# A change to a kernel

A Trainium2 kernel in raw Bass. Each change is traced through the code before it is run; then its result is given, and at the end why.

## The inputs

From the reference program:

~~~python
D_MODEL = 1024
BATCH = 1
SEQ = 1024
DEPTH = 1
SSM_EXPAND = 2
SSM_D_INNER = SSM_EXPAND * D_MODEL
SSM_HEAD_DIM = 64
SSM_HEADS = SSM_D_INNER // SSM_HEAD_DIM
SSM_GROUPS = 8
SSM_STATE = 128
SSM_CONV = 4
SSM_CHUNK = 256
SSM_XBC = SSM_D_INNER + 2 * SSM_GROUPS * SSM_STATE
SC_WIDTH = D_MODEL
SC_CONV = 3
D_IN_PROJ = SSM_D_INNER + SSM_XBC + SSM_HEADS + 4 * SC_WIDTH
SPLIT_Z = SSM_D_INNER
SPLIT_XBC = SPLIT_Z + SSM_XBC
SPLIT_DT = SPLIT_XBC + SSM_HEADS
SPLIT_SCB = SPLIT_DT + SC_WIDTH
SPLIT_SCC = SPLIT_SCB + SC_WIDTH
SPLIT_SCX = SPLIT_SCC + SC_WIDTH
N_BRANCH = 2
DN_ALPHA = (2 * DEPTH) ** 0.25
DN_BETA = (8 * DEPTH) ** -0.25
LN_EPS = 1e-5
RMS_EPS = 1e-5
DT_MIN = 1e-3
DT_MAX = 1e-1
kernel_name = "hybrid_ssd_shortconv_gated_merge"
_drawn_inputs = setup_inputs
def setup_inputs(seed: int = 0) -> dict:
    key = jax.random.key(seed)
    ks = jax.random.split(key, 20)
    f32 = jnp.float32
    nrm = lambda k, shape, sc: jax.random.normal(k, shape, f32) * sc
    u_dt = jax.random.uniform(ks[7], (DEPTH, SSM_HEADS), f32)
    dt0 = jnp.exp(u_dt * (math.log(DT_MAX) - math.log(DT_MIN)) + math.log(DT_MIN))
    dt_bias = dt0 + jnp.log(-jnp.expm1(-dt0))
    return {
        "x": nrm(ks[0], (BATCH, SEQ, D_MODEL), 1.0),
        "c": nrm(ks[1], (BATCH, D_MODEL), 1.0),
        "w_mod": nrm(ks[2], (DEPTH, D_MODEL, 3 * D_MODEL), 0.5 * D_MODEL ** -0.5),
        "b_mod": nrm(ks[3], (DEPTH, 3 * D_MODEL), 0.01),
        "w_in": nrm(ks[4], (DEPTH, D_MODEL, D_IN_PROJ), D_MODEL ** -0.5),
        "conv_ssm_w": nrm(ks[5], (DEPTH, SSM_CONV, SSM_XBC), SSM_CONV ** -0.5),
        "conv_ssm_b": nrm(ks[6], (DEPTH, SSM_XBC), 0.01),
        "dt_bias": dt_bias,
        "a_log": jnp.log(jax.random.uniform(ks[8], (DEPTH, SSM_HEADS), f32, 1.0, 16.0)),
        "d_skip": 1.0 + nrm(ks[9], (DEPTH, SSM_HEADS), 0.1),
        "ssm_norm_w": 1.0 + nrm(ks[10], (DEPTH, SSM_D_INNER), 0.1),
        "conv_sc_w": nrm(ks[11], (DEPTH, SC_CONV, SC_WIDTH), SC_CONV ** -0.5),
        "w_branch_a": nrm(ks[12], (DEPTH, SSM_D_INNER, D_MODEL), DN_BETA * SSM_D_INNER ** -0.5),
        "w_branch_b": nrm(ks[13], (DEPTH, SC_WIDTH, D_MODEL), DN_BETA * SC_WIDTH ** -0.5),
        "w_gate": nrm(ks[14], (DEPTH, D_MODEL, N_BRANCH * D_MODEL), D_MODEL ** -0.5),
        "b_gate": nrm(ks[15], (DEPTH, N_BRANCH * D_MODEL), 0.01),
        "w_out": nrm(ks[16], (DEPTH, D_MODEL, D_MODEL), DN_BETA * D_MODEL ** -0.5),
        "ln_g": 1.0 + nrm(ks[17], (DEPTH, D_MODEL), 0.1),
        "ln_b": nrm(ks[18], (DEPTH, D_MODEL), 0.01),
    }
def setup_inputs(seed=0):
    import zlib
    import numpy as np
    out = dict(_drawn_inputs(seed))
    spreads = {}
    factors = {'b_mod': 8.0,
     'conv_ssm_b': 8.0,
     'd_skip': 8.0,
     'ssm_norm_w': 6.386,
     'b_gate': 30.065,
     'ln_b': 5.848}
    for name, (base, spread) in spreads.items():
        noise = np.random.default_rng([zlib.crc32(name.encode()), seed]).standard_normal(out[name].shape)
        drawn = base * np.exp(spread * noise) if base else spread * noise
        out[name] = __import__('jax').numpy.asarray(drawn.astype(out[name].dtype))
    for name, factor in factors.items():
        out[name] = (out[name] * factor).astype(out[name].dtype)
    return out
~~~

## The kernel

This version passes the check below. Parts that the changes do not touch are left out, as marked.

~~~python
import concourse.bass as bass
from concourse import mybir
F32 = mybir.dt.float32
F32R = mybir.dt.float32r
ALU = mybir.AluOpType
ACT = mybir.ActivationFunctionType
P = 128
SEQ = 1024
D = 1024
KT = D // P
TT = SEQ // P
HALF = 512
INNER = 2 * D
GROUPS = 8
GW = INNER // GROUPS
HEADS = 32
HPG = HEADS // GROUPS
HD = 64
XB_COL = INNER
B_COL = XB_COL + INNER
C_COL = B_COL + GROUPS * P
DT_COL = C_COL + GROUPS * P
SCB_COL = DT_COL + HEADS
SCC_COL = SCB_COL + D
SCX_COL = SCC_COL + D
SCG_COL = SCX_COL + D
LN_EPS = 1e-5
RMS_EPS = 1e-5
ALPHA = 2.0 ** 0.25
CONV_B = 128
SC_W = CONV_B + 32
B_MOD = SC_W + 24
B_GATE = B_MOD + 24
NORM_W = B_GATE + 16
C_VEC = NORM_W + 16
N_PAR = C_VEC + 8
U_C, U_C2, U_DT, U_B0 = 0, 32, 48, 49
U_B = U_B0 + 6
U_D0 = U_B + 8 * 7
U_TAIL = U_D0 + 1
U_D = U_TAIL + 1
U_E = U_D + 8
Q_C = 16
Q_C2 = Q_C + 64
Q_DT = Q_C2 + 32
Q_B0 = Q_DT + 2
Q_B = Q_B0 + 16
Q_D0 = Q_B + 32 * 7
Q_TAIL = Q_D0 + 2
Q_D = Q_TAIL + 14
Q_END = Q_D + 16
T_B0 = 5
T_B = T_B0 + 6
T_TAIL = T_B + 10 * 7
P_B = 2
FIN = 9
class Lin:
    def __init__(self, c, k=0, i=None):
        self.c, self.k, self.i = c, k, i
    def __add__(self, o):
        return Lin(self.c + o, self.k, self.i)
    def __mul__(self, o):
        return Lin(self.c * o, self.k * o, self.i)
    def over(self, d):
        assert self.k % d == 0
        return Lin(self.c // d, self.k // d, self.i)
    def mod(self, d):
        assert self.k % d == 0
        return self.c % d
    def val(self):
        return self.c if self.k == 0 else self.i * self.k + self.c
def at(v):
    return v if isinstance(v, Lin) else Lin(v)
def wait(eng, sem, value):
    v = at(value)
    if v.k == 0 and v.c <= 0:
        return
    eng.wait_ge(sem, v.val())
def run(eng, body, first, stop, step=1, peel=0):
    for n in range(first, first + peel * step, step):
        body(Lin(n))
    lo = first + peel * step
    count = (stop - lo) // step
    with eng.Fori(0, count) as i:
        body(Lin(lo, step, i))
def build(nc, x, c, w_mod, b_mod, w_in, conv_ssm_w, conv_ssm_b, dt_bias, a_log, d_skip,
          ssm_norm_w, conv_sc_w, w_branch_a, w_branch_b, w_gate, b_gate, w_out, ln_g, ln_b,
          spill, acum_dram, out):
    base = [1152]
    def place(name, shape, dt=F32, offset=None):
        size = 4
        for n in shape[1:]:
            size *= n
        size = (size + 31) // 32 * 32
        where = base[0] if offset is None else offset
        if offset is None:
            base[0] += size
        return nc.alloc_sbuf_tensor_at(name, shape, dt, offset=where)
    K = 1024
# ... lines 100 to 110 left out
    ones = place("ones", [P, P])
    par = place("par", [P, N_PAR])
    conv_half = place("conv_half", [P, 160])
    sc_half = place("sc_half", [P, 24])
    gate_half = place("gate_half", [P, 16])
    gate_slot = place("gate_slot", [P, 2])
    ac_g = place("ac_g", [P, TT, HPG])
    dt_g = place("dt_g", [P, TT, HPG])
    te_g = place("te_g", [P, TT, HPG])
    d_g = place("d_g", [P, HPG])
    nw_g = place("nw_g", [P, 2])
    shift = place("shift", [P, 8])
    scale1 = place("scale1", [P, 8])
    gate_col = place("gate_col", [P, 8])
    eps = place("eps", [P, 2])
    stats = place("stats", [P, 4, 2, 6])
    aggr = place("aggr", [P, 4, 2])
    rstd = place("rstd", [P, 4])
    neg_mean = place("neg_mean", [P, 4])
    d_row = place("d_row", [P, HEADS])
    dtb_row = place("dtb_row", [P, HEADS])
    exp_a = place("exp_a", [P, HEADS])
    dt_t = place("dt_t", [P, TT, HEADS])
    decay_in = place("decay_in", [P, TT, HEADS])
    to_end = place("to_end", [P, TT, HEADS])
    chunk_decay = place("chunk_decay", [P, TT, HEADS])
    acum = place("acum", [P, TT, HEADS])
    sq_sum = place("sq_sum", [P, TT])
    y_rstd = place("y_rstd", [P, TT])
    stats_e = place("stats_e", [P, 2, 6])
    aggr_e = place("aggr_e", [P, 2])
    rstd_e = place("rstd_e", [P, 1])
    r0 = base[0]
    def in_r(name, shape, kb, dt=F32):
        return place(name, shape, dt, offset=r0 + int(kb * K))
    xt = place("xt", [P, TT, D], F32, offset=a32)
    wm = in_r("wm", [P, KT, 2048], 0)
# ... lines 148 to 150 left out
    wg = place("wg", [P, KT, 1024], F32, offset=a32)
# ... lines 152 to 204 left out
    dense = [nc.alloc_psum_tensor(f"dense{k}", [P, 512], F32) for k in range(4)]
    tb = [nc.alloc_psum_tensor(f"tb{k}", [P, 512], F32) for k in range(2)]
    pb = nc.alloc_psum_tensor("pb", [P, 512], F32)
    yb = nc.alloc_psum_tensor("yb", [P, 512], F32)
    banks8 = dense + tb + [pb, yb]
    S = nc.alloc_semaphore
    x_in = [S("x_in0"), S("x_in1")]
    wm_in = [S(f"wm_in{k}") for k in range(4)]
# ... lines 213 to 228 left out
    ln_s = S("ln_steps")
    ln_sqrt = S("ln_sqrt")
    mod_filled = S("mod_filled")
    mod_s = S("mod_steps")
# ... lines 233 to 240 left out
    xn_s = S("x_normed")
    wsum_s = S("weighted_row_steps")
# ... lines 243 to 264 left out
    def x_fill(q):
        return q // 8 * 4 + q % 4, q // 4 % 2
    def bank_of(q):
        return at(q).mod(4)
    def t_bank(k):
        return at(k).mod(2)
    def use_of(q):
        return at(q).over(4) if at(q).k else Lin(at(q).c // 4)
    def w_cols(w, col, width=P):
        v = at(col)
        cols = w[:, v.c:v.c + width] if v.k == 0 else w[:, bass.ds(nc.sync.snap(v.val()), width)]
        return cols.rearrange("(k p) f -> p k f", p=P)
    def w_rows(w, row_tile):
        v = at(row_tile) * P
        return w[v.c:v.c + P, :] if v.k == 0 else w[bass.ds(nc.sync.snap(v.val()), P), :]
    def col(t, j, n=1):
        v = at(j)
        return t[:, v.c:v.c + n] if v.k == 0 else t[:, bass.ds(v.val(), n)]
    def heads_of(t, ck, g):
        v = at(g) * HPG
        return t[:, ck, v.c:v.c + HPG] if v.k == 0 else t[:, ck, bass.ds(v.val(), HPG)]
    def head_col(t, ck, g, h):
        v = at(g) * HPG + h
        return t[:, ck, v.c:v.c + 1] if v.k == 0 else t[:, ck, bass.ds(v.val(), 1)]
    def tile_of(t, f):
        v = at(f)
        return t[:, v.c, :] if v.k == 0 else t[:, bass.ds(v.val(), 1), :].rearrange("p a n -> p (a n)")
    win, wmod, wgate = w_in[0], w_mod[0], w_gate[0]
    wa, wb, wout = w_branch_a[0], w_branch_b[0], w_out[0]
    def units_b(g):
        if at(g).k == 0 and at(g).c == 0:
            return Lin(U_B0), Lin(Q_B0), Lin(T_B0)
        g1 = at(g) + (-1)
        return g1 * 8 + U_B, g1 * 32 + Q_B, g1 * 10 + T_B
    def u_lo_tile(engine, ops, q):
        kt, t = x_fill(q)
        h = slice(HALF * t, HALF * (t + 1))
        engine.wait_ge(uhi_s, q + 1)
        ops.tensor_tensor(u_lo[:, kt, h], uf[:, q % 2, :], u_hi[:, kt, h], ALU.subtract).then_inc(ulo_s[q // 8], 1)
    with nc.Block() as block:
        @block.sync
        def _(sp):
            def load(n, src):
                n = at(n)
                wait(sp, lo_done, n + (-1))
                dst = raw[:, n.mod(2), :]
                if len(src.shape) == 3:
                    dst = dst.rearrange("p (k f) -> p k f", k=KT)
                sp.dma_start(dst, src).then_inc(w_in_s[n.mod(2)], 16)
# ... lines 314 to 327 left out
            for dst, src in ((dtb_row, dt_bias), (alog_row, a_log), (d_row, d_skip)):
                sp.dma_start(dst[:], src.partition_broadcast(P).rearrange("p a d -> p (a d)")).then_inc(heads_in, 16)
            for k in (0, 2, 1, 3):
                sp.dma_start(wm[:, :, 512 * k:512 * (k + 1)],
                             w_cols(wmod, 512 * k, 512)).then_inc(wm_in[k], 16)
            def sc_units(b):
                for j, start in enumerate((SCC_COL, SCX_COL, SCG_COL, SCB_COL)):
                    load(b * 4 + U_C + j, w_cols(win, b * P + start))
                    if b.k == 0 and j == 3:
                        sp.wait_ge(filled, 16)
                        sp.dma_start(wg[:], w_cols(wmod, 2048, 1024)).then_inc(wg_in, 16)
            run(sp, sc_units, 0, 8, peel=1)
            def c2_units(f):
                for j in range(2):
                    load(f * 2 + U_C2 + 2 * j, w_cols(wgate, f * P + D + j * P))
                    load(f * 2 + U_C2 + 2 * j + 1, w_cols(wb, f * P + j * P))
# ... lines 344 to 393 left out
        def _(act):
            nc_act = nc.scalar
            def split_hi(n, done):
                n = at(n)
                wait(act, w_in_s[n.mod(2)], (n.over(2) if n.k else Lin(n.c // 2)) * 16 + 16)
                wait(act, filled, done)
                nc_act.copy(w_hi[:, n.mod(4), :], raw[:, n.mod(2), :]).then_inc(hi_done, 1)
            act.wait_ge(t_filled, 1)
            nc_act.copy(par[:], tb[0][:, 0:N_PAR]).then_inc(t_free, 1)
            act.wait_ge(consts, 6)
            for t in range(2):
                act.wait_ge(ln_s, 14 * t + 12)
                nc_act.activation(rstd[:], aggr[:, :, 1], ACT.Sqrt, bias=eps[:, 0:1]).then_inc(ln_sqrt, 1)
                act.wait_ge(ln_s, 14 * t + 14)
                for j in range(4):
                    xr_ = xt[:, 4 * t + j, :]
                    nc_act.activation(xr_, xr_, ACT.Identity, bias=neg_mean[:, j:j + 1]).then_inc(xn_s, 1)
                for j in range(4):
                    xr_ = xt[:, 4 * t + j, :]
                    act.wait_ge(xn_s, 8 * t + j + 1)
                    nc_act.mul(xr_, xr_, rstd[:, j:j + 1]).then_inc(xn_s, 1)
            for q in range(16):
                kt, t = x_fill(q)
                act.wait_ge(filled, q + 1)
                if q % 8 == 0:
                    act.wait_ge(mod_s, q // 4 + 2)
                if q >= 2:
                    act.wait_ge(ulo_s[(q - 2) // 8], (q - 2) % 8 + 1)
                nc_act.activation(uf[:, q % 2, :], dense[q % 4][:], ACT.Identity, bias=shift[:, kt:kt + 1],
                                  scale=scale1[:, kt:kt + 1]).then_inc(evac[q % 4], 1)
                act.wait_ge(evac[q % 4], q // 4 + 1)
                nc_act.copy(u_hi[:, kt, HALF * t:HALF * (t + 1)], uf[:, q % 2, :]).then_inc(uhi_s, 1)
                if q in (7, 11):
                    split_hi(q // 4 - 1, 0)
            for n in (2, 3):
                split_hi(n, 0)
            act.wait_ge(heads_in, 48)
            nc_act.activation(exp_a[:], alog_row[:], ACT.Exp).then_inc(dta, 1)
            def sc_block(b):
                n, q = b * 4 + U_C, b * 8 + Q_C
                for t in range(2):
                    if t == 0 and b.k == 0:
                        act.wait_ge(ulo_s[1], 8)
                    elif t == 0:
                        wait(act, sc_s, b * 6)
                    wait(act, filled, q + t + 1)
                    nc_act.copy(cv[:, HALF * t:HALF * (t + 1)],
                                dense[bank_of(q + t)][:]).then_inc(evac[bank_of(q + t)], 1)
                split_hi(n + 4, q + 2)
                split_hi(n + 5, q + 4)
                for t in range(2):
                    wait(act, filled, q + 4 + t + 1)
                    nc_act.activation(sg[:, HALF * t:HALF * (t + 1)], dense[bank_of(q + 4 + t)][:],
                                      ACT.Tanh, scale=0.5).then_inc(sc_tanh, 1)
                split_hi(n + 6, q + 6)
                split_hi(n + 7, q + 8)
            run(act, sc_block, 0, 8, peel=1)
            def store_mb(f, j):
                q = f * 4 + Q_C2 + 2
                for t in range(2):
                    wait(act, evac[bank_of(q + t)], use_of(q + t) + 1)
                dst = spill[f.c] if f.k == 0 else spill[bass.ds(f.val(), 1)].rearrange("a p n -> (a p) n")
                act.dma_start(dst, mb[:, j, :]).then_inc(stored[j], 16)
            def c2_pair(f):
                for j in range(2):
                    n, q = f * 2 + U_C2 + 2 * j, f * 4 + Q_C2 + 4 * j
                    if j == 0:
                        wait(act, gslot_s, f.over(2) + 1 if f.k else 1)
                    if j or f.k:
                        store_mb(f + (j - 1), 1 - j)
                    for t in range(2):
                        if j == 0 and t == 0 and f.k == 0:
                            act.wait_ge(sc_s, 48)
                        wait(act, filled, q + t + 1)
                        wait(act, evac[bank_of(q + t + 2)], use_of(q + t + 2))
                        nc_act.activation(tgb[:, HALF * t:HALF * (t + 1)], dense[bank_of(q + t)][:],
                                          ACT.Tanh, scale=0.5, bias=gate_slot[:, j:j + 1]
                                          ).then_inc(evac[bank_of(q + t)], 1)
                    split_hi(n + 4, q + 2)
                    split_hi(n + 5, q + 4)
# ... lines 474 to 480 left out
            def dt_acts():
                act.wait_ge(dts, 1)
                nc_act.activation(dtv[2][:], dtv[1][:], ACT.Exp, scale=-1.0).then_inc(dta, 1)
                act.wait_ge(dts, 2)
                nc_act.activation(dtv[4][:], dtv[3][:], ACT.Ln).then_inc(dta, 1)
            def decay_acts():
                act.wait_ge(t_filled, 3)
                flat = "p c h -> p (c h)"
                nc_act.activation(decay_in[:].rearrange(flat), tb[0][:, 0:256], ACT.Exp).then_inc(dta, 1)
                nc_act.activation(to_end[:].rearrange(flat), tb[0][:, 256:512], ACT.Exp).then_inc(dta, 1)
                nc_act.copy(acum[:].rearrange(flat), tb[0][:, 0:256]).then_inc(t_free, 1)
                for k in range(2):
                    act.wait_ge(t_filled, 4 + k)
                    nc_act.copy(acum_t[:, HALF * k:HALF * (k + 1)], tb[(3 + k) % 2][0:32, :]).then_inc(t_free, 1)
                act.wait_ge(t_free, 5)
                act.dma_start(acum_dram, acum_t[:]).then_inc(acum_stored, 16)
                act.wait_ge(p_filled, 2)
                nc_act.activation(chunk_decay[:].rearrange(flat), pb[:, 0:256], ACT.Exp).then_inc(p_free, 1)
            def group(g):
                first = g.k == 0
# ... lines 501 to 503 left out
                def load_acb(g, cp):
                    v = at(g) * HPG
                    rows_ = slice(v.c, v.c + HPG) if v.k == 0 else bass.ds(nc.scalar.snap(v.val()), HPG)
                    src = acum_dram[rows_, 2 * P * cp:2 * P * (cp + 1)].partition_broadcast(P)
                    wait(act, exp_ready, g * 40 + 10 * (cp - 1))
                    act.dma_start(acb[:, cp % 2, :, :], src).then_inc(acb_in[cp % 2], 16)
                def evac_half(u, t):
                    q = q0 + 2 * u + t
                    if t == 0:
                        wait(act, conv_s, conv0 + (5 * u - 1))
                    wait(act, filled, q + 1)
                    nc_act.copy(cin[:, 3 + HALF * t:3 + HALF * (t + 1)],
                                dense[bank_of(q)][:]).then_inc(evac[bank_of(q)], 1)
                def tanh(u):
                    src = (bf, cf, xf[0], xf[1])[u]
                    wait(act, conv_s, conv0 + (5 * u + 4))
                    nc_act.activation(th[:], src[:], ACT.Tanh).then_inc(conv_tanh, 1)
                def y_hi_part():
                    k = tt[0]
                    if k == 0:
                        wait(act, nw_s, g)
                    t, j = k // 2, k % 2
                    wait(act, t_filled, t0 + k + 1)
                    nc_act.activation(y_hi[:, j, HALF * t:HALF * (t + 1)], tb[t_bank(t0 + k)][:], ACT.Copy,
                                      scale=nw_g[:, j:j + 1]).then_inc(yhi_s, 1)
                    tt[0] += 1
# ... lines 530 to 572 left out
                def square(ck):
                    wait(act, comb_s, (item + (ck + 1)) * 4)
                    if ck:
                        wait(act, sq_s, item + ck)
                    nc_act.activation(sqj[:], y[:, ck, :], ACT.Square,
                                      accum_out=sq_sum[:, ck:ck + 1]).then_inc(sq_s, 1)
                def decay(ck):
                    if ck % 2 == 0:
                        wait(act, acb_in[ck // 2 % 2], g * 32 + 16 * (ck // 4 + 1))
                    wait(act, ssd_s, (item + (ck - 1)) * 3)
                    for h in range(HPG):
                        nc_act.activation(exp_s[:, ck % 2, h, :], acb[:, ck // 2 % 2, h, P * (ck % 2):P * (ck % 2 + 1)],
                                          ACT.Relu, scale=-1.0, bias=ac_g[:, ck, h:h + 1]).then_inc(exp_ready, 1)
                    wait(act, exp_ready, (item + ck) * 5 + 4)
                    nc_act.activation(exp_s[:, ck % 2, :, :], exp_s[:, ck % 2, :, :], ACT.Exp,
                                      scale=-1.0).then_inc(exp_ready, 1)
                    if ck in (1, 3):
                        load_acb(g, ck // 2 + 2)
# ... lines 591 to 610 left out
            def gate_tanh(f):
                q = Q_D + 2 * f if f else Q_D0
                for t in range(2):
                    act.wait_ge(filled, q + t + 1)
                    if t == 0 and f >= 2:
                        act.wait_ge(mix_s, 3 * f - 5)
                    nc_act.activation(tga[:, f % 2, HALF * t:HALF * (t + 1)], dense[(q + t) % 4][:], ACT.Tanh,
                                      scale=0.5, bias=gate_half[:, f:f + 1]).then_inc(evac[(q + t) % 4], 1)
# ... lines 619 to 646 left out
            for t in range(TT):
                act.wait_ge(fin_s, FIN * t + 6)
                nc_act.activation(rstd_e[:], aggr_e[:, 1:2], ACT.Sqrt, bias=eps[:, 0:1]).then_inc(fin_sqrt, 1)
        @block.gpsimd
        def _(pool):
            g_ = nc.gpsimd
            g_.memset(ones[:], 1.0).then_inc(consts, 1)
            g_.memset(eps[:, 0:1], LN_EPS).then_inc(consts, 1)
            g_.memset(eps[:, 1:2], 4 * RMS_EPS).then_inc(consts, 1)
            pool.wait_ge(consts, 3)
            g_.affine_select(out=ident[:], in_=ones[:], compare_op=ALU.is_equal, fill=0.0, base=0,
# ... lines 658 to 660 left out
            g_.affine_select(out=strict[:], in_=ones[:], compare_op=ALU.is_gt, fill=0.0, base=0,
                             pattern=[[-1, P]], channel_multiplier=1).then_inc(consts, 1)
            def split_lo(n, dst=None):
                n = at(n)
                wait(pool, hi_done, n + 1)
                hi = w_hi[:, n.mod(4), :] if dst is None else wo[dst][0]
                lo = w_lo[:, n.mod(4), :] if dst is None else wo[dst][1]
                g_.tensor_tensor(lo, raw[:, n.mod(2), :], hi, ALU.subtract).then_inc(lo_done, 1)
            def four(n):
                for j in range(4):
                    split_lo(n + j)
# ... lines 672 to 685 left out
            def group(g):
# ... lines 687 to 693 left out
                for ck in range(TT):
# ... lines 695 to 699 left out
                    x4 = xs[:, ck, :].rearrange("p (h d) -> p h d", h=HPG)
                    def weigh(dst, w, n=1):
                        g_.tensor_tensor(dst[:, ck % 2, :].rearrange("p (h d) -> p h d", h=HPG), x4,
                                         w.unsqueeze(2).broadcast_to([P, HPG, HD]), ALU.mult).then_inc(xw_s, n)
# ... lines 704 to 710 left out
                split_lo(n0 + e)
                split_lo(n0 + e + 1)
            run(pool, group, 0, GROUPS, peel=1)
            for n in range(U_D0 + 4, U_E):
                split_lo(n)
            for k in range(KT):
                split_lo(U_E + k, dst=k)
        @block.vector
        def _(dve):
            v = nc.vector
            for t in range(2):
                dve.wait_ge(x_in[t], 16)
                for j in range(4):
                    for k in range(2):
                        v.bn_stats(stats[:, j, k, :], xt[:, 4 * t + j, 512 * k:512 * (k + 1)]).then_inc(ln_s, 1)
                if t:
                    dve.wait_ge(xn_s, 8)
                for j in range(4):
                    dve.wait_ge(ln_s, 14 * t + 8)
                    v.bn_aggr(aggr[:, j, :], stats[:, j, :, :].rearrange("p a b -> p (a b)")).then_inc(ln_s, 1)
                dve.wait_ge(ln_s, 14 * t + 12)
                v.tensor_scalar(neg_mean[:], aggr[:, :, 0], -1.0, None, ALU.mult).then_inc(ln_s, 1)
                dve.wait_ge(ln_sqrt, t + 1)
                v.reciprocal(rstd[:], rstd[:]).then_inc(ln_s, 1)
            dve.wait_ge(t_free, 1)
            v.tensor_scalar(conv_half[:], par[:, 0:160], 0.5, None, ALU.mult).then_inc(par_ready, 1)
            v.tensor_scalar(sc_half[:], par[:, SC_W:SC_W + 24], 0.5, None, ALU.mult).then_inc(par_ready, 1)
            v.tensor_scalar(gate_half[:], par[:, B_GATE:B_GATE + 16], 0.5, None, ALU.mult).then_inc(par_ready, 1)
            def weighted_rows(w, cols, done):
                acc = w[:, 0, cols]
                v.tensor_scalar(acc, acc, par[:, C_VEC:C_VEC + 1], None, ALU.mult).then_inc(wsum_s, 1)
                for k in range(1, KT):
                    dve.wait_ge(wsum_s, done + k)
                    v.scalar_tensor_tensor(out=acc, in0=w[:, k, cols], scalar=par[:, C_VEC + k:C_VEC + k + 1],
                                           in1=acc, op0=ALU.mult, op1=ALU.add).then_inc(wsum_s, 1)
            for i, k in enumerate((0, 2, 1, 3)):
                dve.wait_ge(wm_in[k], 16)
                weighted_rows(wm, slice(512 * k, 512 * (k + 1)), KT * i)
                if i % 2 == 0:
                    continue
                k = i // 2
                h = slice(4 * k, 4 * k + 4)
                bank = (pb, yb)[k]
                dve.wait_ge(mod_filled, k + 1)
                v.tensor_tensor(shift[:, h], bank[:, 0:4], par[:, B_MOD + 4 * k:B_MOD + 4 * k + 4],
                                ALU.add).then_inc(mod_s, 1)
                v.scalar_tensor_tensor(out=scale1[:, h], in0=bank[:, 4:8], scalar=1.0,
                                       in1=par[:, B_MOD + 8 + 4 * k:B_MOD + 12 + 4 * k],
                                       op0=ALU.add, op1=ALU.add).then_inc(mod_s, 1)
            for q in range(8, 16):
                u_lo_tile(dve, v, q)
            def sc_block(b):
                q = b * 8 + Q_C
                if b.k == 0:
                    dve.wait_ge(consts, 7)
                    dve.wait_ge(par_ready, 3)
                for t in range(2):
                    wait(dve, evac[bank_of(q + t)], use_of(q + t) + 1)
                    wait(dve, filled, q + 2 + t + 1)
                    v.tensor_tensor(prod[:, 2 + HALF * t:2 + HALF * (t + 1)], cv[:, HALF * t:HALF * (t + 1)],
                                    dense[bank_of(q + 2 + t)][:], ALU.mult).then_inc(evac[bank_of(q + 2 + t)], 1)
                for t in range(2):
                    wait(dve, evac[bank_of(q + 2 + t)], use_of(q + 2 + t) + 1)
                v.tensor_scalar(cv[:], prod[:, 2:2 + SEQ], col(sc_half, b + 16), None, ALU.mult).then_inc(sc_s, 1)
                for k in (1, 0):
                    wait(dve, sc_s, b * 6 + (2 - k))
                    v.scalar_tensor_tensor(out=cv[:], in0=prod[:, k:k + SEQ], scalar=col(sc_half, b + 8 * k),
                                           in1=cv[:], op0=ALU.mult, op1=ALU.add).then_inc(sc_s, 1)
                for t in range(2):
                    h = slice(HALF * t, HALF * (t + 1))
                    wait(dve, sc_tanh, b * 2 + (t + 1))
                    v.scalar_tensor_tensor(out=sg[:, h], in0=sg[:, h], scalar=1.0, in1=dense[bank_of(q + 4 + t)][:],
                                           op0=ALU.add, op1=ALU.mult).then_inc(evac[bank_of(q + 4 + t)], 1)
                for t in range(2):
                    h = slice(HALF * t, HALF * (t + 1))
                    wait(dve, evac[bank_of(q + 4 + t)], use_of(q + 4 + t) + 1)
                    wait(dve, filled, q + 6 + t + 1)
                    v.tensor_tensor(sg[:, h], sg[:, h], dense[bank_of(q + 6 + t)][:],
                                    ALU.mult).then_inc(evac[bank_of(q + 6 + t)], 1)
                for t in range(2):
                    wait(dve, evac[bank_of(q + 6 + t)], use_of(q + 6 + t) + 1)
                wait(dve, sc_s, b * 6 + 3)
                v.tensor_tensor(cv[:], cv[:], sg[:], ALU.mult).then_inc(sc_s, 1)
                wait(dve, sc_s, b * 6 + 4)
                v.tensor_scalar(tile_of(hb_hi, b), cv[:], 1.0, None, ALU.mult).then_inc(sc_s, 1)
                wait(dve, sc_s, b * 6 + 5)
                v.tensor_tensor(tile_of(hb_lo, b), cv[:], tile_of(hb_hi, b), ALU.subtract).then_inc(sc_s, 1)
            run(dve, sc_block, 0, 8, peel=1)
            dve.wait_ge(wg_in, 16)
            weighted_rows(wg, slice(0, D), 4 * KT)
            def c2_pair(f):
                v.tensor_scalar(gate_slot[:], col(gate_half, f + 8, 2), 1.0, None, ALU.mult).then_inc(gslot_s, 1)
                for j in range(2):
                    q = f * 4 + Q_C2 + 4 * j
                    if f.k:
                        wait(dve, stored[j], (f.over(2)) * 16)
                    for t in range(2):
                        h = slice(HALF * t, HALF * (t + 1))
                        wait(dve, evac[bank_of(q + t)], use_of(q + t) + 1)
                        wait(dve, filled, q + 2 + t + 1)
                        v.scalar_tensor_tensor(out=mb[:, j, h], in0=tgb[:, h], scalar=1.0,
                                               in1=dense[bank_of(q + 2 + t)][:], op0=ALU.add,
                                               op1=ALU.mult).then_inc(evac[bank_of(q + 2 + t)], 1)
            run(dve, c2_pair, 0, 8, step=2, peel=1)
            dve.wait_ge(p_filled, 1)
            v.tensor_tensor(gate_col[:], pb[:, 0:8], par[:, B_MOD + 16:B_MOD + 24], ALU.add).then_inc(p_free, 1)
            def dt_steps():
                bc = dtb_row[:].unsqueeze(1).broadcast_to([P, TT, HEADS])
                dve.wait_ge(t_filled, 2)
                dve.wait_ge(heads_in, 48)
                v.tensor_tensor(dtv[0][:], tb[1][:, 0:256].rearrange("p (c h) -> p c h", c=TT), bc,
                                ALU.add).then_inc(t_free, 1)
                dve.wait_ge(t_free, 2)
                v.scalar_tensor_tensor(out=dtv[1][:], in0=dtv[0][:], scalar=-1.0, in1=dtv[0][:],
                                       op0=ALU.mult, op1=ALU.max).then_inc(dts, 1)
                dve.wait_ge(dta, 2)
                v.tensor_scalar(dtv[3][:], dtv[2][:], 1.0, None, ALU.add).then_inc(dts, 1)
                dve.wait_ge(dts, 2)
                v.tensor_scalar(dtv[5][:], dtv[3][:], -1.0, None, ALU.add).then_inc(dts, 1)
                dve.wait_ge(dts, 3)
                v.tensor_tensor(dtv[6][:], dtv[2][:], dtv[5][:], ALU.subtract).then_inc(dts, 1)
                v.reciprocal(dtv[7][:], dtv[3][:]).then_inc(dts, 1)
                dve.wait_ge(dts, 5)
                v.tensor_tensor(dtv[6][:], dtv[6][:], dtv[7][:], ALU.mult).then_inc(dts, 1)
                v.tensor_scalar(dtv[8][:], dtv[0][:], 0.0, None, ALU.max).then_inc(dts, 1)
                dve.wait_ge(dts, 7)
                v.tensor_tensor(dtv[8][:], dtv[8][:], dtv[6][:], ALU.add).then_inc(dts, 1)
                dve.wait_ge(dts, 8)
                dve.wait_ge(dta, 3)
                v.tensor_tensor(dt_t[:], dtv[8][:], dtv[4][:], ALU.add).then_inc(dts, 1)
                dve.wait_ge(dts, 9)
                v.scalar_tensor_tensor(out=a_t[:], in0=dt_t[:], scalar=-1.0,
                                       in1=exp_a[:].unsqueeze(1).broadcast_to([P, TT, HEADS]),
                                       op0=ALU.mult, op1=ALU.mult).then_inc(dts, 1)
            def y_lo_part(g, t0, k):
                t, j = k // 2, k % 2
                h = slice(HALF * t, HALF * (t + 1))
                wait(dve, yhi_s, (g + (-1)) * 4 + (k + 1))
                v.scalar_tensor_tensor(out=y_lo[:, j, h], in0=tb[t_bank(t0 + k)][:], scalar=col(par, g * 2 + (NORM_W - 2 + j)),
                                       in1=y_hi[:, j, h], op0=ALU.mult, op1=ALU.subtract).then_inc(t_free, 1)
            def add_ya(q, s):
                t, f = s // 8, s % 8
                h = slice(HALF * t, HALF * (t + 1))
                wait(dve, filled, q + 1)
                v.tensor_tensor(ya[:, f, h], ya[:, f, h], dense[bank_of(q)][:],
                                ALU.add).then_inc(evac[bank_of(q)], 1)
            def group(g):
                first = g.k == 0
                n0, q0, t0 = units_b(g)
                conv0 = g * 20
                def group_params():
                    v.tensor_scalar(ac_g[:], heads_of(acum, slice(None), g), 1.0, None, ALU.mult).then_inc(gpar_s, 1)
                    v.tensor_scalar(dt_g[:], heads_of(dt_t, slice(None), g), 1.0, None, ALU.mult).then_inc(gpar_s, 1)
                    v.tensor_scalar(te_g[:], heads_of(to_end, slice(None), g), 1.0, None, ALU.mult).then_inc(gpar_s, 1)
                    v.tensor_scalar(d_g[:], col(d_row, g * HPG, HPG), 1.0, None, ALU.mult).then_inc(gpar_s, 1)
                if not first:
                    v.tensor_scalar(nw_g[:], col(par, g * 2 + (NORM_W - 2), 2), 1.0, None, ALU.mult).then_inc(nw_s, 1)
                    group_params()
                if first:
# ... lines 870 to 873 left out
                def taps(u):
                    dst = (bf, cf, xf[0], xf[1])[u]
                    blk = (g + 16, g + 24, g * 2, g * 2 + 1)[u]
                    for t in range(2):
                        q = q0 + 2 * u + t
                        wait(dve, evac[bank_of(q)], use_of(q) + 1)
                    v.tensor_scalar(dst[:], cin[:, 3:3 + SEQ], col(conv_half, blk + 96), col(conv_half, blk + 128),
                                    ALU.mult, ALU.add).then_inc(conv_s, 1)
                    for k in (2, 1, 0):
                        wait(dve, conv_s, conv0 + (5 * u + 3 - k))
                        v.scalar_tensor_tensor(out=dst[:], in0=cin[:, k:k + SEQ], scalar=col(conv_half, blk + 32 * k),
                                               in1=dst[:], op0=ALU.mult, op1=ALU.add).then_inc(conv_s, 1)
                def silu(u):
                    dst = (bf, cf, xf[0], xf[1])[u]
                    wait(dve, conv_tanh, g * 4 + (u + 1))
                    v.scalar_tensor_tensor(out=dst[:], in0=th[:], scalar=1.0, in1=dst[:],
                                           op0=ALU.add, op1=ALU.mult).then_inc(conv_s, 1)
# ... lines 891 to 992 left out
            for f in range(KT):
# ... lines 994 to 1004 left out
                dve.wait_ge(mixb_in[f % 2], 16 * (f // 2 + 1))
                v.tensor_tensor(mt[:], mt[:], mixb[:, f % 2, :], ALU.add).then_inc(mix_s, 1)
                dve.wait_ge(mixhi_s, f + 1)
                v.tensor_tensor(mix_lo[:, f, :], mt[:], mix_hi[:, f, :], ALU.subtract).then_inc(mix_s, 1)
            dve.wait_ge(gateb_s, 2)
            dve.wait_ge(lnp_in, 32)
            for t in range(TT):
# ... lines 1012 to 1015 left out
                for b in range(2):
# ... lines 1017 to 1020 left out
                    v.scalar_tensor_tensor(out=res[:, h], in0=xr[:, t % 2, h], scalar=ALPHA, in1=res[:, h],
                                           op0=ALU.mult, op1=ALU.add).then_inc(fin_s, 1)
                    dve.wait_ge(fin_s, s0 + 2 * b + 1)
                    v.bn_stats(stats_e[:, b, :], res[:, h]).then_inc(fin_s, 1)
                dve.wait_ge(fin_s, s0 + 4)
                v.bn_aggr(aggr_e[:], stats_e[:].rearrange("p a b -> p (a b)")).then_inc(fin_s, 2)
                if t >= 2:
                    dve.wait_ge(out_s[t % 2], 16 * (t // 2))
# ... lines 1029 to 1031 left out
                dve.wait_ge(fin_sqrt, t + 1)
                v.reciprocal(rstd_e[:], rstd_e[:]).then_inc(fin_s, 1)
                dve.wait_ge(fin_s, s0 + 8)
                v.scalar_tensor_tensor(out=ob[:, t % 2, :], in0=ob[:, t % 2, :], scalar=rstd_e[:, 0:1],
                                       in1=lnb_b[:], op0=ALU.mult, op1=ALU.add).then_inc(fin_s, 1)
        @block.tensor
        def _(pe):
            mm = nc.tensor.matmul
            tr = nc.tensor.transpose
            def three(bank, s_hi, s_lo, m_hi, m_lo, start, stop):
                mm(bank, s_hi, m_hi, start=start, stop=False)
                mm(bank, s_hi, m_lo, start=False, stop=False)
                return mm(bank, s_lo, m_hi, start=False, stop=stop)
            def half_unit(n, q, t, a_hi=u_hi, a_lo=u_lo):
                n, q = at(n), at(q)
                s = n.mod(4)
                h = slice(HALF * t, HALF * (t + 1))
                if t == 0:
                    wait(pe, lo_done, n + 1)
                if n.k == 0 and n.c == U_C:
                    pe.wait_ge(ulo_s[0], 8)
                    pe.wait_ge(ulo_s[1], (4, 8)[t])
                wait(pe, evac[bank_of(q)], use_of(q))
                for k in range(KT):
                    f = slice(P * k, P * (k + 1))
                    last = three(dense[bank_of(q)][:], w_hi[:, s, f], w_lo[:, s, f],
                                 a_hi[:, k, h], a_lo[:, k, h], k == 0, k == KT - 1)
                last.then_inc(filled, 1)
            pe.wait_ge(rows_in, 16 * 7)
            pe.wait_ge(consts, 4)
            tr(tb[0][:, 0:P], rows[:, 0, :], ident[:])
            tr(tb[0][:, P:N_PAR], rows[0:N_PAR - P, 1, :], ident[0:N_PAR - P, 0:N_PAR - P]).then_inc(t_filled, 1)
            pe.wait_ge(t_free, 1)
            for k2 in range(2):
                def x_to_features(qs):
                    for q in qs:
                        kt, t = x_fill(q)
                        pe.wait_ge(xn_s, 8 * (t + 1))
                        wait(pe, evac[q % 4], q // 4)
                        for j in range(4):
                            last = tr(dense[q % 4][:, P * j:P * (j + 1)], xt[:, 4 * t + j, P * kt:P * (kt + 1)],
                                      ident[:])
                        last.then_inc(filled, 1)
                if k2 == 0:
                    x_to_features(range(4))
                pe.wait_ge(wsum_s, 2 * KT * (k2 + 1))
                for j in range(8):
                    col0 = P * (4 * k2 + j % 4) + (j // 4) * D
                    last = mm((pb, yb)[k2][:, j:j + 1], wm[:, 0, col0:col0 + P], ones[:, 0:1], start=True, stop=True)
                last.then_inc(mod_filled, 1)
                x_to_features(range(4, 8) if k2 == 0 else range(8, 16))
            def sc_block(b):
                for j in range(4):
                    for t in range(2):
                        half_unit(b * 4 + U_C + j, b * 8 + (Q_C + 2 * j + t), t)
            run(pe, sc_block, 0, 8, peel=1)
            def c2_pair(f):
                for j in range(2):
                    n, q = f * 2 + (U_C2 + 2 * j), f * 4 + (Q_C2 + 4 * j)
                    for t in range(2):
                        half_unit(n, q + t, t)
                    if j == 0 and f.k == 0:
                        pe.wait_ge(sc_s, 48)
                    for t in range(2):
                        half_unit(n + 1, q + 2 + t, t, hb_hi, hb_lo)
            run(pe, c2_pair, 0, 8, step=2, peel=1)
            pe.wait_ge(wsum_s, 5 * KT)
            for j in range(8):
                last = mm(pb[:, j:j + 1], wg[:, 0, P * j:P * (j + 1)], ones[:, 0:1], start=True, stop=True)
            last.then_inc(p_filled, 1)
            for t in range(2):
                half_unit(U_DT, Q_DT + t, t)
            def y_transposes(g, t0, k):
                t, j = k // 2, k % 2
                if k == 0:
                    wait(pe, yn_s, g * 9)
                wait(pe, t_free, t0 + (k - 1))
                for cc in range(4):
                    last = tr(tb[t_bank(t0 + k)][:, P * cc:P * (cc + 1)], y[:, 4 * t + cc, P * j:P * (j + 1)], ident[:])
                last.then_inc(t_filled, 1)
            def ya_fill(n, q, s):
                t, f = s // 8, s % 8
                h, fs = slice(HALF * t, HALF * (t + 1)), slice(P * f, P * (f + 1))
                wait(pe, evac[bank_of(q)], use_of(q))
                for j in range(2):
                    sl = (n + j).mod(4)
                    last = three(dense[bank_of(q)][:], w_hi[:, sl, fs], w_lo[:, sl, fs],
                                 y_hi[:, j, h], y_lo[:, j, h], j == 0, j == 1)
                last.then_inc(filled, 1)
            def group(g):
# ... lines 1122 to 1124 left out
                def halves(u, t):
                    half_unit(n0 + u, q0 + (2 * u + t), t)
                def to_tokens(k):
                    wait(pe, conv_s, g * 20 + (5, 15, 20)[k % 3])
                    wait(pe, t_free, t0 + (k0 + k - 1))
                    src = (bf, xf[0], xf[1])[k % 3]
                    for cc in range(4):
                        cs = slice(HALF * (k // 3) + P * cc, HALF * (k // 3) + P * (cc + 1))
                        last = tr(tb[t_bank(t0 + (k0 + k))][:, P * cc:P * (cc + 1)], src[:, cs], ident[:])
                    last.then_inc(t_filled, 1)
# ... lines 1135 to 1148 left out
                if first:
# ... lines 1150 to 1152 left out
                    mm(tb[0][:, 0:256], tri[:], at_, start=True, stop=True)
                    mm(tb[0][:, 256:512], strict[:], at_, start=True, stop=True).then_inc(t_filled, 1)
                    mm(pb[:, 0:256], ones[:], at_, start=True, stop=True).then_inc(p_filled, 1)
                    for k in range(2):
                        pe.wait_ge(t_free, 2 + k)
# ... lines 1158 to 1183 left out
                def prep(ck):
                    cs = slice(P * ck, P * (ck + 1))
                    if ck == 0:
                        wait(pe, conv_s, g * 20 + 20)
                    wait(pe, p_free, item + (ck + P_B))
                    last = mm(pb[:, 0:P], bf[:, cs], cf[:, cs], start=True, stop=True)
                    if ck < TT - 1:
                        wait(pe, xw_s, (item + ck) * 3 + 1)
                        if ck % 4 == 0:
                            wait(pe, t_free, t0 + (k0 + (1 if ck == 0 else 4)))
                        last = mm(pb[:, GW:2 * GW], bt[:, ck, :], x_end[:, ck % 2, :], start=True, stop=True)
                    last.then_inc(p_filled, 1)
# ... lines 1196 to 1208 left out
                def z_tile(ck):
                    q = zq + ck
                    s = zn.mod(4)
                    cs = slice(P * ck, P * (ck + 1))
                    if ck == 0:
                        wait(pe, lo_done, zn + 2)
                    wait(pe, evac[bank_of(q)], use_of(q))
                    for k in range(KT):
                        f = slice(P * k, P * (k + 1))
                        last = three(dense[bank_of(q)][:, 0:GW], u_hi[:, k, cs], u_lo[:, k, cs],
                                     w_hi[:, s:s + 2, f], w_lo[:, s:s + 2, f], k == 0, k == KT - 1)
                    last.then_inc(filled, 1)
# ... lines 1221 to 1250 left out
            def out_tile(t, k, b):
                ts, cs = slice(P * t, P * (t + 1)), slice(512 * b, 512 * (b + 1))
                return three(banks8[2 * (t % 4) + b][:], mix_hi[:, k, ts], mix_lo[:, k, ts],
                             wo[k][0][:, cs], wo[k][1][:, cs], k == 0, k == KT - 1)
# ... lines 1255 to 1268 left out
_INS = ["x", "c", "w_mod", "b_mod", "w_in", "conv_ssm_w", "conv_ssm_b", "dt_bias", "a_log", "d_skip",
        "ssm_norm_w", "conv_sc_w", "w_branch_a", "w_branch_b", "w_gate", "b_gate", "w_out", "ln_g", "ln_b"]
def kernel(**inputs):
# ... lines 1272 to 1276 left out
    for name in _INS:
        a = np.ascontiguousarray(inputs[name])
        arrays[f"in_{name}"] = a
        args.append(nc.dram_tensor(f"in_{name}", a.shape, mybir.dt.from_np(a.dtype), kind="ExternalInput").ap())
    args.append(nc.dram_tensor("spill", (KT, P, SEQ), F32, kind="Internal").ap())
    args.append(nc.dram_tensor("acum", (HEADS, SEQ), F32, kind="Internal").ap())
    args.append(nc.dram_tensor("out_0", (1, SEQ, D), F32, kind="ExternalOutput").ap())
# ... lines 1284 to 1287 left out
~~~

## The check

Each version is built for the chip and then run in the instruction-level simulator with its race detector on. The run must end, and the outputs must be finite and agree with the reference within bounds. A version can fail by a data race, a semaphore race, a deadlock, NaN or inf, wrong values, a read of memory that it has not written, or a refusal by the build. The simulator fills memory that was never written with NaN and refuses most reads of bytes that still belong to an earlier tile.

## Change 1, to the kernel above

~~~diff
--- before.py
+++ after.py
@@ -5,6 +5,7 @@
 ALU = mybir.AluOpType
 ACT = mybir.ActivationFunctionType
 P = 128
+DVE_TILES = 6
 SEQ = 1024
 D = 1024
 KT = D // P
@@ -124,9 +125,9 @@
     gate_col = place("gate_col", [P, 8])
     eps = place("eps", [P, 2])
     stats = place("stats", [P, 4, 2, 6])
-    aggr = place("aggr", [P, 4, 2])
-    rstd = place("rstd", [P, 4])
-    neg_mean = place("neg_mean", [P, 4])
+    aggr = place("aggr", [P, 2, 4, 2])
+    rstd = place("rstd", [P, 2, 4])
+    neg_mean = place("neg_mean", [P, 2, 4])
     d_row = place("d_row", [P, HEADS])
     dtb_row = place("dtb_row", [P, HEADS])
     exp_a = place("exp_a", [P, HEADS])
@@ -403,20 +404,20 @@
             act.wait_ge(consts, 6)
             for t in range(2):
                 act.wait_ge(ln_s, 14 * t + 12)
-                nc_act.activation(rstd[:], aggr[:, :, 1], ACT.Sqrt, bias=eps[:, 0:1]).then_inc(ln_sqrt, 1)
+                nc_act.activation(rstd[:, t, :], aggr[:, t, :, 1], ACT.Sqrt, bias=eps[:, 0:1]).then_inc(ln_sqrt, 1)
                 act.wait_ge(ln_s, 14 * t + 14)
                 for j in range(4):
                     xr_ = xt[:, 4 * t + j, :]
-                    nc_act.activation(xr_, xr_, ACT.Identity, bias=neg_mean[:, j:j + 1]).then_inc(xn_s, 1)
+                    nc_act.activation(xr_, xr_, ACT.Identity, bias=neg_mean[:, t, j:j + 1]).then_inc(xn_s, 1)
                 for j in range(4):
                     xr_ = xt[:, 4 * t + j, :]
                     act.wait_ge(xn_s, 8 * t + j + 1)
-                    nc_act.mul(xr_, xr_, rstd[:, j:j + 1]).then_inc(xn_s, 1)
+                    nc_act.mul(xr_, xr_, rstd[:, t, j:j + 1]).then_inc(xn_s, 1)
             for q in range(16):
                 kt, t = x_fill(q)
                 act.wait_ge(filled, q + 1)
                 if q % 8 == 0:
-                    act.wait_ge(mod_s, q // 4 + 2)
+                    act.wait_ge(mod_s, 4 * (q // 8 + 1))
                 if q >= 2:
                     act.wait_ge(ulo_s[(q - 2) // 8], (q - 2) % 8 + 1)
                 nc_act.activation(uf[:, q % 2, :], dense[q % 4][:], ACT.Identity, bias=shift[:, kt:kt + 1],
@@ -720,43 +721,49 @@
             v = nc.vector
             for t in range(2):
                 dve.wait_ge(x_in[t], 16)
+                if t:
+                    dve.wait_ge(ln_s, 12)
                 for j in range(4):
                     for k in range(2):
                         v.bn_stats(stats[:, j, k, :], xt[:, 4 * t + j, 512 * k:512 * (k + 1)]).then_inc(ln_s, 1)
-                if t:
-                    dve.wait_ge(xn_s, 8)
                 for j in range(4):
                     dve.wait_ge(ln_s, 14 * t + 8)
-                    v.bn_aggr(aggr[:, j, :], stats[:, j, :, :].rearrange("p a b -> p (a b)")).then_inc(ln_s, 1)
+                    v.bn_aggr(aggr[:, t, j, :], stats[:, j, :, :].rearrange("p a b -> p (a b)")).then_inc(ln_s, 1)
                 dve.wait_ge(ln_s, 14 * t + 12)
-                v.tensor_scalar(neg_mean[:], aggr[:, :, 0], -1.0, None, ALU.mult).then_inc(ln_s, 1)
+                v.tensor_scalar(neg_mean[:, t, :], aggr[:, t, :, 0], -1.0, None, ALU.mult).then_inc(ln_s, 1)
                 dve.wait_ge(ln_sqrt, t + 1)
-                v.reciprocal(rstd[:], rstd[:]).then_inc(ln_s, 1)
+                v.reciprocal(rstd[:, t, :], rstd[:, t, :]).then_inc(ln_s, 1)
             dve.wait_ge(t_free, 1)
             v.tensor_scalar(conv_half[:], par[:, 0:160], 0.5, None, ALU.mult).then_inc(par_ready, 1)
             v.tensor_scalar(sc_half[:], par[:, SC_W:SC_W + 24], 0.5, None, ALU.mult).then_inc(par_ready, 1)
             v.tensor_scalar(gate_half[:], par[:, B_GATE:B_GATE + 16], 0.5, None, ALU.mult).then_inc(par_ready, 1)
-            def weighted_rows(w, cols, done):
+            def weighted_rows(w, cols, tiles, done, between=None):
                 acc = w[:, 0, cols]
                 v.tensor_scalar(acc, acc, par[:, C_VEC:C_VEC + 1], None, ALU.mult).then_inc(wsum_s, 1)
-                for k in range(1, KT):
+                for k in range(1, tiles):
+                    if k == tiles // 2 and between:
+                        between()
                     dve.wait_ge(wsum_s, done + k)
                     v.scalar_tensor_tensor(out=acc, in0=w[:, k, cols], scalar=par[:, C_VEC + k:C_VEC + k + 1],
                                            in1=acc, op0=ALU.mult, op1=ALU.add).then_inc(wsum_s, 1)
+            def shift_scale(k):
+                h = slice(4 * k, 4 * k + 4)
+                bank, part = (pb, yb)[k], tb[1 - k]
+                dve.wait_ge(mod_filled, 2 * k + 1)
+                v.tensor_tensor(shift[:, h], part[:, 0:4], par[:, B_MOD + 4 * k:B_MOD + 4 * k + 4],
+                                ALU.add).then_inc(mod_s, 1)
+                v.scalar_tensor_tensor(out=scale1[:, h], in0=part[:, 4:8], scalar=1.0,
+                                       in1=par[:, B_MOD + 8 + 4 * k:B_MOD + 12 + 4 * k],
+                                       op0=ALU.add, op1=ALU.add).then_inc(mod_s, 1)
+                dve.wait_ge(mod_filled, 2 * k + 2)
+                for j, dst in enumerate((shift, scale1)):
+                    dve.wait_ge(mod_s, 4 * k + j + 1)
+                    v.tensor_tensor(dst[:, h], dst[:, h], bank[:, 4 * j:4 * j + 4], ALU.add).then_inc(mod_s, 1)
             for i, k in enumerate((0, 2, 1, 3)):
                 dve.wait_ge(wm_in[k], 16)
-                weighted_rows(wm, slice(512 * k, 512 * (k + 1)), KT * i)
-                if i % 2 == 0:
-                    continue
-                k = i // 2
-                h = slice(4 * k, 4 * k + 4)
-                bank = (pb, yb)[k]
-                dve.wait_ge(mod_filled, k + 1)
-                v.tensor_tensor(shift[:, h], bank[:, 0:4], par[:, B_MOD + 4 * k:B_MOD + 4 * k + 4],
-                                ALU.add).then_inc(mod_s, 1)
-                v.scalar_tensor_tensor(out=scale1[:, h], in0=bank[:, 4:8], scalar=1.0,
-                                       in1=par[:, B_MOD + 8 + 4 * k:B_MOD + 12 + 4 * k],
-                                       op0=ALU.add, op1=ALU.add).then_inc(mod_s, 1)
+                weighted_rows(wm, slice(512 * k, 512 * (k + 1)), DVE_TILES, DVE_TILES * i,
+                              between=(lambda: shift_scale(0)) if i == 2 else None)
+            shift_scale(1)
             for q in range(8, 16):
                 u_lo_tile(dve, v, q)
             def sc_block(b):
@@ -797,7 +804,7 @@
                 v.tensor_tensor(tile_of(hb_lo, b), cv[:], tile_of(hb_hi, b), ALU.subtract).then_inc(sc_s, 1)
             run(dve, sc_block, 0, 8, peel=1)
             dve.wait_ge(wg_in, 16)
-            weighted_rows(wg, slice(0, D), 4 * KT)
+            weighted_rows(wg, slice(0, D), KT, 4 * DVE_TILES)
             def c2_pair(f):
                 v.tensor_scalar(gate_slot[:], col(gate_half, f + 8, 2), 1.0, None, ALU.mult).then_inc(gslot_s, 1)
                 for j in range(2):
@@ -1074,10 +1081,19 @@
                         last.then_inc(filled, 1)
                 if k2 == 0:
                     x_to_features(range(4))
-                pe.wait_ge(wsum_s, 2 * KT * (k2 + 1))
+                pe.wait_ge(wm_in[k2], 16)
+                pe.wait_ge(wm_in[k2 + 2], 16)
+                bank = (pb, yb)[k2]
                 for j in range(8):
                     col0 = P * (4 * k2 + j % 4) + (j // 4) * D
-                    last = mm((pb, yb)[k2][:, j:j + 1], wm[:, 0, col0:col0 + P], ones[:, 0:1], start=True, stop=True)
+                    for k in range(DVE_TILES, KT):
+                        last = mm(tb[1 - k2][:, j:j + 1], wm[:, k, col0:col0 + P], par[:, C_VEC + k:C_VEC + k + 1],
+                                  start=k == DVE_TILES, stop=k == KT - 1)
+                last.then_inc(mod_filled, 1)
+                pe.wait_ge(wsum_s, 2 * DVE_TILES * (k2 + 1))
+                for j in range(8):
+                    col0 = P * (4 * k2 + j % 4) + (j // 4) * D
+                    last = mm(bank[:, j:j + 1], wm[:, 0, col0:col0 + P], ones[:, 0:1], start=True, stop=True)
                 last.then_inc(mod_filled, 1)
                 x_to_features(range(4, 8) if k2 == 0 else range(8, 16))
             def sc_block(b):
@@ -1095,7 +1111,7 @@
                     for t in range(2):
                         half_unit(n + 1, q + 2 + t, t, hb_hi, hb_lo)
             run(pe, c2_pair, 0, 8, step=2, peel=1)
-            pe.wait_ge(wsum_s, 5 * KT)
+            pe.wait_ge(wsum_s, 4 * DVE_TILES + KT)
             for j in range(8):
                 last = mm(pb[:, j:j + 1], wg[:, 0, P * j:P * (j + 1)], ones[:, 0:1], start=True, stop=True)
             last.then_inc(p_filled, 1)
~~~

### Trace

1. The diff, in order.
- `DVE_TILES = 6`: a new constant.
- `aggr`, `rstd`, `neg_mean`: gain a middle index of 2.
- ACT layernorm: indexes those three by `t`. The `mod_s` wait before `q` 0 and 8 goes from 2, 4 to 4, 8.
- DVE layernorm: adds `wait_ge(ln_s, 12)` for t=1 and drops `wait_ge(xn_s, 8)`.
- `weighted_rows`: takes `tiles` and `between`. `shift_scale` reads `tb[1-k]` and then `pb`/`yb`, and makes four `mod_s` increments.
- `wg` call: `KT` tiles, base 24.
- PE: new partial matmuls over k=6,7 into `tb[1-k2]`, waits on `wm_in`, a second `mod_filled` increment, and a `wsum_s` wait of 12 or 24. The later wait becomes 32.

2. Sizes. `aggr` goes from 32 to 64 bytes. `rstd` and `neg_mean` go from 16 to 32 bytes, both already padded to 32 by `(size + 31) // 32 * 32`. Growth is 32 bytes per partition. The total cannot be formed, since the placements are partly left out.

3. Layernorm counts. Each `t` adds 8 `bn_stats`, 4 `bn_aggr`, 1 `neg_mean` and 1 reciprocal, which is 14. For t=1 the waits are 22 (14+8), 26 (14+12) and, on ACT, 28. All increments of `ln_s` come from DVE, so no other engine can satisfy a wait early.

4. Does dropping `xn_s` 8 expose a write after read? It guarded `aggr`, `neg_mean` and `rstd` against ACT's t=0 reads. Now t=1 writes `aggr[:, 1]`, `neg_mean[:, 1, :]` and `rstd[:, 1, :]`, while ACT's t=0 instructions read index 0. `stats` is still single. The t=1 `bn_stats` rewrites it after `ln_s` 12 = 8+4, when all four t=0 `bn_aggr` have completed. Their `xt` tiles are 4..7, and ACT is changing 0..3. The separate slots close this.

5. Is `rstd` itself ordered? ACT's Sqrt waits 14t+12, the reciprocal waits `ln_sqrt` t+1, and ACT's use waits 14t+14. `aggr[:, t, :, 1]` is [P,4] with step 2, matching `rstd[:, t, :]`. ACT changes `xt` only after 14t+14, past the `bn_stats` that read it.

6. `wsum_s` by hand. Each `wm` call increments 6 times: one `tensor_scalar` and k=1..5. For i=0 the waits are 1..5. For i=2, done=12, the first instruction makes 13, k=1 makes 14 and k=2 makes 15. At k=3 `between` runs, then the wait is 15, already reached. For i=3, done=18 and the end is 24. PE's waits 12 and 24 match two and four finished chunks. `wg` starts at 24 with waits 25..31 and ends at 32. PE's `4 * DVE_TILES + KT` is 32.

7. Columns and chunks. At k2=0, `col0` covers 0..511 and 1024..1535, which are chunks 0 and 2. At k2=1 it covers 512..1023 and 1536..2047, which are chunks 1 and 3. PE waits `wm_in[k2]` and `wm_in[k2 + 2]`, exactly those. PE reads rows k=6,7. DVE writes only row 0 in place and reads 1..5. No byte of the new matmul operand has a compute writer.

8. Is `par` ready for PE? ACT writes it from `tb[0]` with `t_free` 1, and PE has `pe.wait_ge(t_free, 1)` before the k2 loop. Column `C_VEC + k` is the same scalar that DVE uses for tile k, and contraction over partitions gives the sum over that tile's rows. Tiles 0..5 on DVE plus 6,7 on PE cover all eight once. Both operands are F32 with 128 partitions, the same kind as `ones[:, 0:1]`.

9. PSUM accumulation. For each column j, k=6 has start and k=7 stops at once. The Trainium skill's PSUM page says a start clears the written bits of the whole bank in those quadrants but not the data. Column j is finished before j+1 starts, so no open group is cut.

10. Are the banks free? k2=0 writes `tb[1]`, not yet used in the printed code. k2=1 writes `tb[0]`, whose reader ACT finished at `t_free` 1. While DVE reads `tb[1]` in `shift_scale(0)`, PE may write `tb[0]`, `yb` or `dense`, which are different banks. DVE reads `tb[1]` only after `mod_filled` 1, and `pb` only after 2. At k=1 the values are 3 for `tb[0]` and 4 for `yb`, matching the order of PE's increments.

11. Could later fills of `tb` overtake these reads? The dt and group transposes come after PE's `wsum_s` 32 in queue order. Those increments come from DVE's `wg` work, issued after both `shift_scale` calls. There is also a direct chain: `mod_s` 8 releases ACT's q=8 evacuation, and PE needs `evac[0]` at 3 before q=16. Either one closes it.

12. `shift_scale` values. Part plus bias is written into `shift` (4k+1), part plus 1 plus bias into `scale1` (4k+2). The adds of `bank[:, 0:4]` and `bank[:, 4:8]` wait 4k+1 and 4k+2 respectively, so each reads a completed first step; the ends are 4 and 8. Each instruction has a single PSUM input. ACT's waits of 4 at q=0 and 8 at q=8 cover `kt` 0..3 and 4..7.

13. Does the interleaving deadlock? DVE stops inside i=2 for `mod_filled` 2. PE needs transposes q=0..3 (`xn_s` 8), `wm_in[0]`, `wm_in[2]` and `wsum_s` 12, all obtainable before i=2. PE's q=4 then waits `evac[0]` 1, which ACT gives after `mod_s` 4, made by DVE in `shift_scale(0)`. PE next needs `wsum_s` 24, and DVE finishes i=2,3 without PE. `shift_scale(1)` then needs 3 and 4, which PE issues before q=8..15.

14. The tail of that chain. PE's q=12 waits `evac[0]` 3, from ACT's q=8, which needs `mod_s` 8. ACT's q=8,9 need `ulo_s[0]` 7 and 8, and q=10 needs `ulo_s[1]` 1 from DVE's loop after `shift_scale(1)`. DVE's q=8 needs `uhi_s` 9 from ACT. The chain ends with no circle. The writers for q<8 are left out.

15. Reuse of the `wm` region. `cv` is first written after `ulo_s[1]` 8, behind all DVE work on `wm`. Other waits on `wsum_s`, `mod_s` or `mod_filled` in left-out lines are undecided and not guessed at.

16. Weighing: no fault follows from the printed lines. The riskiest new access is PE's reuse of `tb[0]` and `tb[1]` for partial sums, closed by `pe.wait_ge(t_free, 1)` before them and by `dve.wait_ge(mod_filled, 2 * k + 1)` for the reads. The expectation is that the outputs agree with the reference, the remaining doubt lying in the unseen aliases and waits.

Verdict before the run: it passes the check (chance of passing: 86 in 100).

### Result

The version passed the check.

## Why change 1 passed

A near version failed with a data race:

~~~text
PsumBankConflict: PSUM bank conflict (core 0): DVE READ(pb) and the earlier PE WRITE(pb) both use PSUM bank 6, partitions 0-31, and nothing orders them: the earlier instruction is PE instruction #42 and engine DVE is only synchronized with PE instructions through #34.
Prior Instruction I-3420 :  PE Matmult out=[dt.float32@pb_set+7:[[512, 128], [1, 1]]] in=[dt.float32@ones_57_set:[[128, 128], [1, 1]], dt.float32@wm_90_set+1408:[[16384, 128], [1, 128]]] start_tensor_calc=True stop_tensor_calc=True tile_size=(128, 128) tile_position=(0, 0)  update:S[mod_filled]++1
[cut]
~~~

From that version to this one:

~~~diff
--- before.py
+++ after.py
@@ -749,9 +749,9 @@
             def shift_scale(k):
                 h = slice(4 * k, 4 * k + 4)
-                bank = (pb, yb)[k]
+                bank, part = (pb, yb)[k], tb[1 - k]
                 dve.wait_ge(mod_filled, 2 * k + 1)
-                v.tensor_tensor(shift[:, h], bank[:, 8:12], par[:, B_MOD + 4 * k:B_MOD + 4 * k + 4],
+                v.tensor_tensor(shift[:, h], part[:, 0:4], par[:, B_MOD + 4 * k:B_MOD + 4 * k + 4],
                                 ALU.add).then_inc(mod_s, 1)
-                v.scalar_tensor_tensor(out=scale1[:, h], in0=bank[:, 12:16], scalar=1.0,
+                v.scalar_tensor_tensor(out=scale1[:, h], in0=part[:, 4:8], scalar=1.0,
                                        in1=par[:, B_MOD + 8 + 4 * k:B_MOD + 12 + 4 * k],
                                        op0=ALU.add, op1=ALU.add).then_inc(mod_s, 1)
@@ -1088,5 +1088,5 @@
                     col0 = P * (4 * k2 + j % 4) + (j // 4) * D
                     for k in range(DVE_TILES, KT):
-                        last = mm(bank[:, 8 + j:9 + j], wm[:, k, col0:col0 + P], par[:, C_VEC + k:C_VEC + k + 1],
+                        last = mm(tb[1 - k2][:, j:j + 1], wm[:, k, col0:col0 + P], par[:, C_VEC + k:C_VEC + k + 1],
                                   start=k == DVE_TILES, stop=k == KT - 1)
                 last.then_inc(mod_filled, 1)
~~~

The riskiest place is `shift_scale`. After `dve.wait_ge(mod_filled, 2 * k + 1)`, DVE reads the partial sums while PE, released by the `wsum_s` wait, may be writing the full-row sums into `pb` or `yb`. At i=2 DVE has already made the 12 increments PE waits for, so nothing holds PE back.

What keeps it right is `bank, part = (pb, yb)[k], tb[1 - k]`, together with the matmul into `tb[1 - k2][:, j:j + 1]`. The reads after the first wait touch `tb[1]` or `tb[0]`; `pb` and `yb` are read only after `mod_filled` reaches 2 or 4, when PE's second batch is complete.

The near version kept the partials in columns 8 to 15 of the same bank. Its message names exactly that: a DVE read of `pb` against a PE write at `pb_set+7` with `ones` as moving operand, the last full-row matmul, whose update makes `mod_filled` 2. DVE was synchronized only through PE instruction #34, eight earlier, consistent with having waited for `mod_filled` 1.

The deciding rule is the PSUM page's: two engines may not access one bank in one quadrant at once, even in disjoint columns. The message applies it per bank and partitions 0-31.

On a chip. No chip run of this version is shown, and a pass in the simulator leaves that open.

The trace in hindsight. Step 10 decided it: it set the `tb` reads against PE's writes by bank and matched the `mod_filled` values 1 to 4. Its list of those writes is false, though: during the `tb[1]` reads of `shift_scale(0)` PE may be writing `pb`, which the step omits, and cannot yet write `tb[0]`, `yb` or `dense`, because q=4 waits for `evac[0]` 1, which ACT gives only after `mod_s` 4. The conclusion stands, since `pb` is also a different bank from `tb[1]`. Step 9's column argument alone would not have been enough, because collisions go by bank.

One unsupported step: step 15 says `cv` is first written "behind all DVE work on `wm`"; the order holds, since `ulo_s[1]` 8 needs DVE's loop after `shift_scale(1)`, but that `cv` overlays `wm` is a guess, its placement being left out. That step contradicts no printed line.

Step 11 has a false count: before q=16 PE waits for `evac[0]` at `use_of(16)`, which is 4, and 3 is the wait before q=12; the order it argues for still holds. Steps 11 and 14 lean partly on left-out transposes and `ulo_s[0]` writers. The pass settles, for the simulator, the doubts about unseen aliases and waits.

To carry over. When a reduction is split so that one engine reads a first PSUM result while TensorE writes a second, check that the two lie in different banks (or quadrants) or that one of the two, the read or the later write, waits for the other; disjoint columns do not suffice.
